# A change to a kernel

A Trainium2 kernel in raw Bass. Each change is traced through the code before it is run; then its result is given, and at the end why.

## The inputs

From the reference program:

~~~python
D_MODEL = 1024
BATCH = 1
SEQ = 256
DEPTH = 2
DEC_BATCH = 8
DEC_SEQ = 1
PAST_LEN = 2048
PAGE_SIZE = 128
PLE_DIM = 256
EPS = 1e-6
ROPE_BASE = 10000.0
CONV_DIM = 512
CONV_WIDTH = 31
CONV_STATE = CONV_WIDTH - 1
RET_HEADS = 4
RET_DK = 128
RET_DV = 256
RET_CHUNK = 128
MLA_HEADS = 8
MLA_Q_LORA = 384
MLA_KV_LORA = 256
MLA_NOPE = 64
MLA_ROPE = 32
MLA_V = 64
MLA_QK = MLA_NOPE + MLA_ROPE
MLA_QBLOCK = 128
D_FF = -(-8 * D_MODEL // (3 * 256)) * 256
IN_SIZES = (2 * CONV_DIM, RET_HEADS * RET_DK, RET_HEADS * RET_DK, RET_HEADS * RET_DV, RET_HEADS * RET_DV,
            MLA_Q_LORA, MLA_KV_LORA, MLA_ROPE, 3 * D_MODEL)
IN_DIM = sum(IN_SIZES)
kernel_name = 'hybrid_conv_retention_mla_decoder_step'
~~~

The reference program's inputs, by name, type and shape:

~~~text
x_prompt: float32 [1, 256, 1024]
x_sample: float32 [8, 1, 1024]
p_prompt: float32 [2, 1, 256, 256]
p_sample: float32 [2, 8, 1, 256]
cache_ckv: float32 [2, 160, 128, 256]
cache_kpe: float32 [2, 160, 128, 32]
state_ret: float32 [2, 8, 4, 128, 256]
state_conv: float32 [2, 8, 30, 512]
page_table: int32 [8, 16]
g_mix: float32 [2, 1024]
w_in: float32 [2, 1024, 7840]
w_dw: float32 [2, 31, 512]
b_dw: float32 [2, 512]
g_cln: float32 [2, 512]
b_cln: float32 [2, 512]
w_conv_out: float32 [2, 512, 1024]
g_rgn: float32 [2, 1024]
w_ret_out: float32 [2, 1024, 1024]
g_qa: float32 [2, 384]
w_uq: float32 [2, 384, 768]
g_qn: float32 [2, 96]
g_kva: float32 [2, 256]
w_uk: float32 [2, 256, 512]
w_uv: float32 [2, 256, 512]
g_kn: float32 [2, 96]
w_mla_out: float32 [2, 512, 1024]
w_out: float32 [2, 1024, 1024]
g_ffn: float32 [2, 1024]
w_gate: float32 [2, 1024, 2816]
w_up: float32 [2, 1024, 2816]
w_down: float32 [2, 2816, 1024]
g_ple: float32 [2, 1024]
w_ple_gate: float32 [2, 1024, 1024]
w_ple_proj: float32 [2, 256, 1024]
~~~

## The kernel

This version passes the check below. Parts that the changes do not touch are left out, as marked.

~~~python
from contextlib import ExitStack
import numpy as np
import concourse.bass as bass
from concourse import mybir
F32 = mybir.dt.float32
F32R = mybir.dt.float32r
I32 = mybir.dt.int32
ALU = mybir.AluOpType
ACT = mybir.ActivationFunctionType
AX = mybir.AxisListType
ds = bass.ds
P = 128
DEPTH, D, TP, NB = 2, 1024, 256, 8
T = TP + NB
KT = D // P
# ... lines 16 to 19 left out
HM, NOPE, ROPE, VD = 8, 64, 32, 64
QK = NOPE + ROPE
QL, KVL = 384, 256
PAST, PAGE = 2048, 128
NT = PAST // PAGE
FF = 2816
FT = FF // P
# ... lines 27 to 31 left out
B0, C0 = {}, {}
NBLK = NCHUNK = 0
for _name, _b, _c in STAGES:
    B0[_name], C0[_name] = NBLK, NCHUNK
    NBLK += _b
    NCHUNK += _c
RING = 4
# ... lines 39 to 48 left out
for _name, _w in (("g_mix", KT), ("g_ffn", KT), ("g_ple", KT), ("w_dw", CT * 32), ("b_dw", CT), ("g_cln", CT),
                  ("b_cln", CT), ("g_rgn", KT), ("g_qa", 3), ("g_kva", 2), ("g_qn", 1), ("g_kn", 1)):
    VEC[_name] = _n
# ... lines 52 to 58 stand in the diff
        base = -(-nc.sbuf_base // 32) * 32
        top = [0]
        names = {}
        def at_offset(name, cols, offset, dt=F32, shape=None):
            names[name] = (offset, cols * 4)
            return nc.alloc_sbuf_tensor_at(name, [P] + (shape or [cols]), dt, offset=base + offset)
        def place(name, shape, dt=F32):
            cols = int(np.prod(shape))
            off = top[0]
            top[0] += -(-cols * 4 // 32) * 32
            return at_offset(name, cols, off, dt, list(shape))
        xT = place("xT", [KT, T])
        h_hi = place("h_hi", [KT, T], F32R)
        h_lo = place("h_lo", [KT, T], F32R)
        w_raw = [place(f"w_raw{r}", [8 * P]) for r in range(RING)]
        w_hi = [place(f"w_hi{r}", [8 * P], F32R) for r in range(RING)]
# ... lines 75 to 78 left out
        pages = place("pages", [NB * NT], I32)
# ... lines 80 to 84 left out
        off_ukt = top[0]
        uk_t = place("uk_t", [HM, 256])
        zt = place("zt", [4, T])
# ... lines 88 to 94 stand in the diff
        qt_hi = place("qt_hi", [NB, 2, HM], F32R)
        qt_lo = place("qt_lo", [NB, 2, HM], F32R)
# ... lines 97 to 105 stand in the diff
        gate = place("gate", [KT, T])
        off_s = top[0]
        s_hi = place("s_hi", [KT, T], F32R)
        s_lo = place("s_lo", [KT, T], F32R)
# ... lines 110 to 115 stand in the diff
        o = off_u
# ... lines 117 to 120 left out
        qk = at_offset("qk", KT * T, o, F32, [KT, T]); o += KT * T * 4
# ... lines 122 to 130 left out
        state = [at_offset(f"state{i}", 1024, off_ukt + 4096 * i, F32, [HR, DV]) for i in range(2)]
# ... lines 132 to 143 stand in the diff
        qa_lo = at_offset("qa_lo", 3 * T, off_s + 3 * T * 4, F32R, [3, T])
        ckvT = at_offset("ckvT", 2 * T, off_s + 6 * T * 4, F32, [2, T])
        km = at_offset("km", HM * T, off_s + 8 * T * 4, F32, [HM, T])
# ... lines 147 to 161 stand in the diff
        assert base + total <= nc.sbuf_usable_end, (base, total, end1, end2, a_end, nc.sbuf_usable_end)
        ctx.enter_context(nc.sbuf_tensor("arena", [P, (base + total - nc.sbuf_base) // 4 + 1], F32))
        bank = [ctx.enter_context(nc.psum_tensor(f"bank{i}", [P, 512], F32)) for i in range(8)]
        DMA = 16
        class Sem:
            def __init__(self, name, per=1, credit=0):
                self.s = ctx.enter_context(nc.semaphore(name))
                self.per, self.credit = per, credit
            def at(self, l, n):
                return l * self.per + (n + self.credit)
        settled = {e: Sem(f"settled_{i}") for i, e in enumerate((nc.sync.engine, nc.gpsimd.engine, nc.tensor.engine, nc.vector.engine))}
        def settle(eng):
            eng.sem_inc(settled[eng.engine].s, 1)
# ... lines 175 to 177 left out
            def one(self):
                self.n += 1
                return 1
# ... lines 181 to 184 left out
        ident = tb("ident", P)
        ones = tb("ones", P)
        tables_loaded = Sem("tables_loaded")
        w_loaded = [Sem(f"w_loaded{r}", 16 * ((NBLK - r + RING - 1) // RING)) for r in range(RING)]
        w_split = Sem("w_split", NBLK, 1)
        w_high = Sem("w_high", NBLK)
        w_begun = Sem("w_begun", NBLK)
        chunk_ready = Sem("chunk_ready", NCHUNK)
        chunk_free = Sem("chunk_free", NCHUNK, 4)
        h_high = Sem("h_high", 3 * KT)
        h_low = Sem("h_low", 3 * KT)
        x_sq = Sem("x_sq", 3 * KT)
        x_sum = Sem("x_sum", 3 * KT)
        x_root = Sem("x_root", 3)
        rstd_ready = Sem("rstd_ready", 3)
        NEXP = 4 + 8 + 24 + FT + 8
        exp_ready = Sem("exp_ready", NEXP)
# ... lines 202 to 242 left out
        gn_root = Sem("gn_root", HR)
# ... lines 244 to 250 stand in the diff
        kvq_sum = Sem("kvq_sum", 2)
# ... lines 252 to 256 left out
        own_stored = Sem("own_stored", 32)
# ... lines 258 to 280 left out
        at_o = Sem("at_o", HM)
# ... lines 282 to 288 stand in the diff
        c_kss = Sem("c_kss", NB)
# ... lines 290 to 308 left out
        t_lat = Sem("t_lat", NB)
        t_fin = Sem("t_fin", NB)
        uvs_ready = Sem("uvs_ready")
        uvs_copied = Sem("uvs_copied")
        mla_high = Sem("mla_high")
        mla_split = Sem("mla_split")
        mix_done = Sem("mix_done", KT)
# ... lines 316 to 321 left out
        p_low = Sem("p_low")
# ... lines 323 to 331 stand in the diff
            sp.dma_start(xT[:, :, :], x_in).then_inc(tables_loaded.s, DMA)
            sp.dma_start(vecs[:, :, :], vec_in).then_inc(tables_loaded.s, DMA)
            sp.dma_start(pages[0:1, :], pages_in).then_inc(tables_loaded.s, DMA)
            sp.wait_ge(tables_loaded.s, 4 * DMA)
            with sp.Fori(0, DEPTH) as l:
# ... lines 337 to 340 left out
                def load_blocks(a, b):
                    whole = (b - a) // RING
                    if whole > 0:
                        with sp.Fori(0, whole) as j:
                            for r in range(RING):
                                load_block(j * RING + (a + r), r, j * RING + (a + r - RING + 1))
                    for n in range(a + whole * RING, b):
                        load_block(n, n % RING, n - RING + 1)
                sp.wait_ge(w_split.s, w_split.at(l, 0))
                sp.dma_start(conv_stage[:, :, :, :], conv_in[ds(l, 1)].rearrange("o p c b w -> (o p) c b w"))\
                    .then_inc(conv_state_loaded.s, DMA)
                for r in range(RING):
                    load_block(r, r, 0)
# ... lines 354 to 360 stand in the diff
                def store_state(b, i):
                    sp.wait_ge(st_new.s, st_new.at(l, b + 1))
                    sp.dma_start(ret_sample_out[ds(l * NB + b, 1)].rearrange("o h d e -> d (o h) e"), state[i][:, :, :])\
                        .then_inc(st_stored[i].s, DMA)
# ... lines 365 to 376 left out
                    sp.wait_ge(st_stored[i].s, st_stored[i].at(l, 64))
# ... lines 378 to 402 stand in the diff
            for i in range(2):
                sp.wait_ge(st_stored[i].s, DEPTH * 64)
            sp.wait_ge(x_final.s, 1)
            sp.dma_start(y_out, xT[:, :, :]).then_inc(y_stored.s, DMA)
            sp.wait_ge(y_stored.s, DMA)
        @block.gpsimd
# ... lines 409 to 432 stand in the diff
            pe.wait_ge(tables_loaded.s, 4 * DMA)
# ... lines 434 to 438 left out
            with pe.Fori(0, DEPTH) as l:
# ... lines 440 to 457 left out
                def stream_chunk(stage, m, kt, rhs, wait_k=None):
                    t0 = m * kt
                    chunk(C0[stage] + m, C0[stage] + m,
                          [(B0[stage] + (t0 + k) // 8, B0[stage] + (t0 + k) // 8, (t0 + k) % 8 * P) for k in range(kt)],
                          rhs, wait_k=wait_k)
                h = (h_hi, h_lo)
                s_ = (s_hi, s_lo)
                def token_sums(w):
                    for k in range(KT):
                        pe.wait_ge(x_sq.s, x_sq.at(l, w * KT + k + 1))
                        mm(bank[4][:, 0:T], ones, et[:, k % 4, :], start=k == 0, stop=k == KT - 1).then_inc(x_sum.s, 1)
                def h_there(w):
                    return lambda k: pe.wait_ge(h_low.s, h_low.at(l, w * KT + k + 1))
                pe.wait_ge(chunk_free.s, chunk_free.at(l, 0))
                token_sums(0)
# ... lines 473 to 593 left out
                for step in range(HM + 3):
# ... lines 595 to 599 left out
                    if 0 <= hd < HM:
# ... lines 601 to 603 left out
                        mm(bank[4 + hd % 2][0:QK, 0:T], rot, qm[0:QK, hd, :], start=True, stop=True).then_inc(uq_rot.s, 1)
# ... lines 605 to 611 stand in the diff
                    if step < HM:
# ... lines 613 to 648 left out
                for hd in range(HM):
# ... lines 650 to 658 left out
                    if hd:
                        pe.wait_ge(at_oc.s, at_oc.at(l, hd))
                    r = slice(hd % 2 * VD, hd % 2 * VD + VD)
# ... lines 662 to 675 stand in the diff
                            pe.wait_ge(c_ktc.s, c_ktc.at(l, b + 1))
                        elif tp >= 2:
                            pe.wait_ge(c_lo.s, c_lo.at(l, b * 8 + (tp - 1)))
# ... lines 679 to 685 stand in the diff
                    for tp in range(NT // 2):
                        if tp + 1 < NT // 2:
                            turn_pair(tp + 1)
                        pe.wait_ge(c_lo.s, c_lo.at(l, b * 8 + (tp + 1)))
                        if tp == 0:
# ... lines 691 to 697 stand in the diff
                            ins = mm(o, kpeT[:, t // 4, :], q_pe[i][:, t % 4, :], start=False, stop=True)
                            if t == NT - 1:
# ... lines 700 to 709 left out
                def tail_step(tail, step):
# ... lines 711 to 717 left out
                    else:
                        pe.wait_ge(t_p.s, t_p.at(l, b + 1))
                        pe.wait_ge(t_l.s, t_l.at(l, b + 1))
# ... lines 721 to 738 stand in the diff
                for hd in range(HM):
# ... lines 740 to 744 left out
                with pe.Fori(0, 2) as i:
                    group("gate_c", i, h)
                pe.wait_ge(mla_split.s, mla_split.at(l, 1))
                for m in range(KT):
                    stream_chunk("mla_out", m, 4, (cv_hi, cv_lo))
                with pe.Fori(0, 2) as i:
                    group("w_out", i, s_, lambda k: pe.wait_ge(mix_low.s, mix_low.at(l, k + 1)))
                token_sums(1)
                with pe.Fori(0, 2 * FT // 4) as i:
                    group("ffn_in", i, h, h_there(1))
# ... lines 755 to 763 left out
        def _(act):
            A = act.activation
            def copy(out, in_, **kw):
                return A(out, in_, ACT.Copy, **kw)
            act.sem_inc(v_copied.s, 1)
# ... lines 769 to 774 stand in the diff
                        copy(h_hi[:, k, :], xT[:, k, :], scale=col(gain, k)).then_inc(h_high.s, 1)
                        if k >= 4:
                            act.wait_ge(x_sum.s, x_sum.at(l, w * KT + k - 3))
# ... lines 778 to 807 stand in the diff
                    copy(v_smp[0:NB, ds(i * 512, 512)], bank[6][0:NB, :]).then_inc(v_copied.s, 1)
# ... lines 809 to 821 left out
                for hd in range(HR):
                    act.wait_ge(ret_o.s, ret_o.at(l, hd + 1))
                    copy(oT[:, 2 * hd:2 * hd + 2, 0:TP], bank[6][:, :].rearrange("p (e t) -> p e t", e=2)).then_inc(ret_oc.s, 1)
                    act.wait_ge(ret_st.s, ret_st.at(l, hd + 1))
# ... lines 826 to 831 stand in the diff
                        act.wait_ge(gn_var.s, gn_var.at(l, hd - 1))
                    e = 2 * (hd % 2)
                    A(et[:, e:e + 2, :], oT[:, 2 * hd:2 * hd + 2, :], ACT.Square).then_inc(gn_sq.s, 1)
# ... lines 835 to 853 left out
# ... lines 854 to 866 stand in the diff
                def head_square(k, buf):
                    if k >= 4:
                        act.wait_ge(hn_done.s, hn_done.at(l, k - 3))
                    A(et[0:QK, k % 4, :], buf, ACT.Square).then_inc(hn_sq.s, 1)
                def head_root(k):
# ... lines 872 to 877 stand in the diff
# ... lines 878 to 909 left out
                for hd in range(HM):
# ... lines 911 to 913 left out
                    copy(ap_t[hd % 2][:, :], bank[6][:, 0:3 * P]).then_inc(at_tc.s, 1)
                    act.wait_ge(at_o.s, at_o.at(l, hd + 1))
                    r = slice(hd % 2 * VD, hd % 2 * VD + VD)
# ... lines 917 to 934 stand in the diff
                        act.wait_ge(c_tr.s, c_tr.at(l, b * 8 + (tp + 1)))
                        copy(ct_hi[tp % 2][:, :, :], bank[4 + tp % 2][:, :].rearrange("p (q k) -> p q k", q=4)).then_inc(c_hi.s, 1)
                    high(0)
                    for tp in range(NT // 2):
                        if tp + 1 < NT // 2:
                            high(tp + 1)
                        for u in range(2):
                            t = 2 * tp + u
                            act.wait_ge(c_kn.s, c_kn.at(l, b * NT + (t + 1)))
                            if t == 0:
                                act.wait_ge(c_kss.s, c_kss.at(l, b + 1))
# ... lines 946 to 951 stand in the diff
                            tail_exp(tail)
                def tail_root(b):
                    act.wait_ge(t_tot.s, t_tot.at(l, b + 1))
                    A(kn_r[:, :, :], kn_r[:, :, :], ACT.Sqrt, scale=1.0 / QK, bias=EPS).then_inc(t_root.s, 1)
                def tail_exp(b):
                    act.wait_ge(t_shift.s, t_shift.at(l, b + 1))
# ... lines 958 to 968 stand in the diff
                copy(oM[:, :, TP:T], bank[4][:, 0:4 * NB].rearrange("p (q b) -> p q b", q=4)).then_inc(uvs_copied.s, 1)
                act.wait_ge(uvs_copied.s, uvs_copied.at(l, 1))
# ... lines 971 to 992 stand in the diff
# ... lines 993 to 997 left out
            tt, stt = v.tensor_tensor, v.scalar_tensor_tensor
            def flat(ap):
# ... lines 1000 to 1006 stand in the diff
                def split_x(w, gain):
                    for k in range(KT):
                        v.wait_ge(h_high.s, h_high.at(l, w * KT + k + 1))
                        stt(h_lo[:, k, :], xT[:, k, :], col(gain, k), h_hi[:, k, :].bitcast(F32), ALU.mult, ALU.subtract)\
                            .then_inc(h_low.s, 1)
                    v.wait_ge(x_root.s, x_root.at(l, w + 1))
                    v.reciprocal(rstd[:, :], rstd[:, :]).then_inc(rstd_ready.s, 1)
                    v.wait_ge(rstd_ready.s, rstd_ready.at(l, w + 1))
# ... lines 1015 to 1162 left out
                        v.tensor_scalar(k_mask[i][0:NB, :], k_smp[0:NB, :], tab[0:NB, ds(b + TAB["ident"], 1)], None, ALU.mult)\
# ... lines 1164 to 1285 left out
                def front(b, i, tail):
                    v.wait_ge(c_ksq.s, c_ksq.at(l, b + 1))
                    v.tensor_reduce(sspe[i][:, :], sq[0][:, :, :].rearrange("p h (a r) -> p (h a) r", r=ROPE), AX.X, ALU.add).then_inc(c_kss.s, 1)
                    def low(tp):
                        v.wait_ge(c_hi.s, c_hi.at(l, b * 8 + (tp + 1)))
                        tt(ct_lo[tp % 2][:, :, :], bank[4 + tp % 2][:, :].rearrange("p (q k) -> p q k", q=4),
                           ct_hi[tp % 2][:, :, :].bitcast(F32), ALU.subtract).then_inc(c_lo.s, 1)
                    low(0)
                    for tp in range(NT // 2):
                        if tp + 1 < NT // 2:
                            low(tp + 1)
                        for u in range(2):
                            t = 2 * tp + u
                            v.wait_ge(c_sq.s, c_sq.at(l, b * NT + (t + 1)))
                            v.tensor_reduce(ssq[i][:, t, :], sq[u][:, :, :], AX.X, ALU.add).then_inc(c_ss.s, 1)
                        if tail is not None and tp in (0, 1, 3, 5, 6, 7):
                            tail_step(tail, (0, 1, 3, 5, 6, 7).index(tp))
                def tail_step(tail, step):
# ... lines 1304 to 1309 left out
                    elif step == 1:
                        v.wait_ge(t_root.s, t_root.at(l, b + 1))
# ... lines 1312 to 1318 stand in the diff
                        v.wait_ge(t_mt.s, t_mt.at(l, b + 1))
                        v.tensor_reduce(small[0:HM, 8:9], bank[2][0:HM, 0:P], AX.X, ALU.max).then_inc(dve_step.s, steps.one())
# ... lines 1321 to 1333 left out
                    else:
                        v.wait_ge(t_lat.s, t_lat.at(l, b + 1))
                        tt(small[:, 56:64], bank[2][:, P + 8:P + 16], small[:, 40:48], ALU.add).then_inc(dve_step.s, steps.one())
                        v.wait_ge(dve_step.s, steps.n)
# ... lines 1338 to 1344 stand in the diff
                            ins = tt(lat[:, c, :, ds(b, 1)].rearrange("p h o -> p (h o)"), small[:, 64 + 8 * c:72 + 8 * c], small[:, 56:64], ALU.mult)
                        ins.then_inc(t_fin.s, 1)
# ... lines 1347 to 1355 stand in the diff
                    tail_step((NB - 1, 1), step)
                v.wait_ge(mla_high.s, mla_high.at(l, 1))
                tt(cv_lo[:, 0:4, :], oM[:, :, :], cv_hi[:, 0:4, :].bitcast(F32), ALU.subtract).then_inc(mla_split.s, 1)
                steps_restart()
                v.wait_ge(mla_split.s, mla_split.at(l, 1))
                settle(v)
                gates("gate_c")
# ... lines 1363 to 1439 left out
def kernel(x_prompt, x_sample, p_prompt, p_sample, cache_ckv, cache_kpe, state_ret, state_conv, page_table,
# ... lines 1441 to 1444 left out
    A = np.asarray
# ... lines 1446 to 1454 left out
    def layer_stream(l):
# ... lines 1456 to 1460 left out
        uq = A(w_uq[l]).reshape(3, P, HM, QK).transpose(1, 2, 0, 3).reshape(P, HM, 3 * QK)
# ... lines 1462 to 1489 left out
    n_phys = cache_ckv.shape[1]
    arrays = {
# ... lines 1492 to 1495 left out
        "uv": np.stack([A(w_uv[l]).reshape(2, P, 512).transpose(1, 0, 2) for l in L]),
# ... lines 1497 to 1504 stand in the diff
    }
# ... lines 1506 to 1522 left out
~~~

## The check

Each version is built for the chip and then run in the instruction-level simulator with its race detector on. The run must end, and the outputs must be finite and agree with the reference within bounds. A version can fail by a data race, a semaphore race, a deadlock, NaN or inf, wrong values, a read of memory that it has not written, or a refusal by the build. The simulator fills memory that was never written with NaN and refuses most reads of bytes that still belong to an earlier tile. The race detector takes semaphore waits and drains, with what follows from them, as order. Queue order serves between TensorE's matmuls and transposes, except in the row-tile case below; on another engine it does not order a compute instruction's write after an earlier compute instruction's read, whatever the distance. It also counts as data races, when nothing orders them, two engines on one PSUM bank and 32-partition quadrant, reads included; two matmuls from different row tiles of one tiling mode into one bank and quadrant; and two Pool instructions in which different Q7 cores both read or both write the same 16 partitions, the cores being counted from each operand's start partition. A wait on an engine's compute instruction covers its earlier compute instructions. Most reads of SBUF or PSUM bytes last written under another tensor's name are refused, padding included.

## Change 1, to the kernel above

~~~diff
--- before.py
+++ after.py
@@ -52,7 +52,7 @@
     _n += _w
 NVEC = _n
 GAMMA = [1.0 - 2.0 ** (-5.0 - h) for h in range(HR)]
-def build(nc, x_in, p_in, stream, uk_in, uv_in, ukt_in, vec_in, tab_in, ckv_in, kpe_in, pages_in, state_in, conv_in,
+def build(nc, x_in, p_in, stream, uk_in, uv_in, ukt_in, vec_in, tab_in, cache_in, pages_in, state_in, conv_in,
           y_out, ckv_out, kpe_out, ret_prompt_out, ret_sample_out, conv_prompt_out, conv_sample_out):
     ctx = ExitStack()
     with ctx:
@@ -88,7 +88,6 @@
         et = place("et", [4, T])
         rstd = place("rstd", [T])
         rsb = place("rsb", [2, T])
-        p_raw = place("p_raw", [2, T])
         kpe_own = place("kpe_own", [T])
         ckv_own = place("ckv_own", [2, NB])
         own = place("own", [HM, NB])
@@ -97,9 +96,9 @@
         qpe4 = place("qpe4", [NB, HM])
         lat = place("lat", [2, HM, NB])
         small = place("small", [96])
-        q_hi = [place(f"q_hi{i}", [2, HM], F32R) for i in range(2)]
-        q_lo = [place(f"q_lo{i}", [2, HM], F32R) for i in range(2)]
-        q_pe = [place(f"q_pe{i}", [4, HM]) for i in range(2)]
+        q_hi = [place(f"q_hi{i}", [2, HM], F32R) for i in range(3)]
+        q_lo = [place(f"q_lo{i}", [2, HM], F32R) for i in range(3)]
+        q_pe = [place(f"q_pe{i}", [4, HM]) for i in range(3)]
         off_mix = top[0]
         mix = place("mix", [KT, T])
         off_g = top[0]
@@ -110,6 +109,7 @@
         off_u = top[0]
         a_hi = at_offset("a_hi", FT * T, off_g, F32R, [FT, T])
         a_lo = at_offset("a_lo", FT * T, off_g + FT * T * 4, F32R, [FT, T])
+        p_raw = at_offset("p_raw", 2 * T, -(-(off_g + 2 * FT * T * 4) // 32) * 32, F32, [2, T])
         p_hi = at_offset("p_hi", 2 * T, off_s, F32R, [2, T])
         p_lo = at_offset("p_lo", 2 * T, off_s + 2 * T * 4, F32R, [2, T])
         yconv = at_offset("yconv", CT * T, off_mix, F32, [CT, T])
@@ -132,12 +132,20 @@
         sT = [at_offset(f"sT{i}", 384, off_ukh + 1536 * i, F32, [384]) for i in range(2)]
         k_mask = [at_offset(f"k_mask{i}", 512, off_ukh + 3072 + 2048 * i, F32, [512]) for i in range(2)]
         ret_stage = at_offset("ret_stage", 1024, names["zt"][0], F32, [HR, DV])
-        ckv = [at_offset(f"ckv{i}", NT * KVL, off_u + 16384 * i, F32, [NT, KVL]) for i in range(2)]
-        kpe = [at_offset(f"kpe{i}", NT * ROPE, off_u + 32768 + 2048 * i, F32, [NT, ROPE]) for i in range(2)]
-        o = off_u + 36864
+        KV = KVL + ROPE
+        cache = [at_offset(f"cache{i}", NT * KV, (off_u, off_u + NT * KV * 4, off_g)[i], F32, [NT, KV]) for i in range(3)]
+        o = off_u + 2 * NT * KV * 4
         vm = at_offset("vm", 2 * 512, o, F32, [2, 512])
-        sq = [at_offset(f"sq{i}", 512, o + 2048 * i, F32, [HM, 64]) for i in range(2)]
-        end2 = o + 4096
+        sq = [at_offset(f"sq{i}", 512, names["et"][0] + 2048 * i, F32, [HM, 64]) for i in range(2)]
+        o += 4096
+        ssq = [at_offset(f"ssq{i}", NT * HM, o + 512 * i, F32, [NT, HM]) for i in range(3)]
+        sspe = [at_offset(f"sspe{i}", NT, o + 1536 + 64 * i, F32, [NT]) for i in range(3)]
+        kn_r = at_offset("kn_r", NT * HM, o + 1728, F32, [NT, HM])
+        sc = at_offset("sc", NT * HM, o + 2240, F32, [NT, HM])
+        pr = at_offset("pr", NT * HM, o + 2752, F32, [NT, HM])
+        kpeT = at_offset("kpeT", 512, o - 4096, F32, [4, P])
+        kpe_n = at_offset("kpe_n", 512, o - 2048, F32, [NT, ROPE])
+        end2 = o + 3264
         qm = at_offset("qm", HM * T, off_g, F32, [HM, T])
         sqg = at_offset("sqg", 5 * T, off_g, F32, [5, T])
         qa_hi = at_offset("qa_hi", 3 * T, off_s, F32R, [3, T])
@@ -147,15 +155,8 @@
         ap_s = [at_offset(f"ap_s{i}", 384, off_ukh + 1536 * i, F32, [384]) for i in range(2)]
         ap_t = [at_offset(f"ap_t{i}", 384, off_ukh + 3072 + 1536 * i, F32, [384]) for i in range(2)]
         oM = at_offset("oM", 4 * T, names["zt"][0], F32, [4, T])
-        ct_hi = [at_offset(f"ct_hi{i}", 512, off_s + 4096 * i, F32R, [4, P]) for i in range(2)]
-        ct_lo = [at_offset(f"ct_lo{i}", 512, off_s + 4096 * i + 2048, F32R, [4, P]) for i in range(2)]
-        kpeT = at_offset("kpeT", 512, off_s + 8192, F32, [4, P])
-        o = off_g
-        ssq = [at_offset(f"ssq{i}", NT * HM, o + 512 * i, F32, [NT, HM]) for i in range(2)]
-        sspe = [at_offset(f"sspe{i}", NT, o + 1024 + 64 * i, F32, [NT]) for i in range(2)]
-        kn_r = at_offset("kn_r", NT * HM, o + 1152, F32, [NT, HM])
-        sc = at_offset("sc", NT * HM, o + 1664, F32, [NT, HM])
-        pr = at_offset("pr", NT * HM, o + 2176, F32, [NT, HM])
+        ct_hi = [at_offset(f"ct_hi{i}", 512, off_ukt + 4096 * i, F32R, [4, P]) for i in range(2)]
+        ct_lo = [at_offset(f"ct_lo{i}", 512, off_ukt + 4096 * i + 2048, F32R, [4, P]) for i in range(2)]
         cv_hi, cv_lo = s_hi, s_lo
         a_end = off_g + 2 * FT * T * 4
         total = max(end1, end2, a_end)
@@ -244,7 +245,8 @@
         gn_y = Sem("gn_y", HR)
         gn_high = Sem("gn_high", HR)
         gn_low = Sem("gn_low", HR)
-        mla_w_loaded = Sem("mla_w_loaded", 48)
+        mla_w_loaded = Sem("mla_w_loaded", 32)
+        p_loaded = Sem("p_loaded", 16)
         ukt_loaded = Sem("ukt_loaded", 16)
         kvq_act = Sem("kvq_act", 5)
         qa_low = Sem("qa_low")
@@ -282,7 +284,8 @@
         at_oc = Sem("at_oc", HM)
         uk_high = Sem("uk_high")
         uk_low = Sem("uk_low")
-        ck_loaded = [Sem(f"ck_loaded{i}", 4 * 32 * NT) for i in range(2)]
+        ck_loaded = [Sem(f"ck_loaded{i}", 16 * NT * ((NB - i + 2) // 3)) for i in range(3)]
+        c_kst = Sem("c_kst", NB)
         c_kt = Sem("c_kt", NB)
         c_ktc = Sem("c_ktc", NB)
         c_ksq = Sem("c_ksq", NB)
@@ -323,9 +326,11 @@
         x_final = Sem("x_final")
         dve_step = Sem("dve_step")
         y_stored = Sem("y_stored", 16)
+        SCORES = (6, 7, 3)
         block = ctx.enter_context(nc.Block())
         CUT_RET = (B0["conv_out"] + RING) // RING * RING
         CUT_CACHE = (B0["gate_c"] + RING) // RING * RING
+        CUT_P = B0["ffn_in"] // RING * RING + RING
         @block.sync
         def _(sp):
             sp.dma_start(tab[:, :], tab_in).then_inc(tables_loaded.s, DMA)
@@ -354,7 +359,6 @@
                 load_blocks(RING, CUT_RET)
                 sp.dma_start(uk[:, :, :], uk_in[ds(l, 1)].rearrange("o p c n -> (o p) c n")).then_inc(mla_w_loaded.s, DMA)
                 sp.dma_start(uv[:, :, :], uv_in[ds(l, 1)].rearrange("o p c n -> (o p) c n")).then_inc(mla_w_loaded.s, DMA)
-                sp.dma_start(p_raw[:, :, :], p_in[ds(l, 1)].rearrange("o p c n -> (o p) c n")).then_inc(mla_w_loaded.s, DMA)
                 def load_state(b, i):
                     sp.dma_start(state[i][:, :, :], state_in[ds(l * NB + b, 1)].rearrange("o h d e -> d (o h) e"))\
                         .then_inc(st_loaded[i].s, DMA)
@@ -378,25 +382,32 @@
                 sp.wait_ge(st_o.s, st_o.at(l, NB))
                 sp.dma_start(uk_t[0:NOPE, :, :], ukt_in[ds(l, 1)].rearrange("o p c n -> (o p) c n")).then_inc(ukt_loaded.s, DMA)
                 load_blocks(CUT_RET, CUT_CACHE)
+                n_phys = cache_in.shape[0] // DEPTH
                 def load_cache(b, i):
-                    for t in range(NT):
-                        page = sp.value_load(pages[0:1, ds(b * NT + t, 1)], min_val=0, max_val=ckv_in.shape[0] // DEPTH - 1)
-                        src = page + l * (ckv_in.shape[0] // DEPTH)
-                        sp.dma_start(ckv[i][:, t, :], ckv_in[ds(src, 1)].rearrange("o p c -> (o p) c")).then_inc(ck_loaded[i].s, DMA)
-                        sp.dma_start(kpe[i][:, t, :], kpe_in[ds(src, 1)].rearrange("o p c -> (o p) c")).then_inc(ck_loaded[i].s, DMA)
+                    with sp.Fori(0, NT // 4) as g:
+                        for u in range(4):
+                            page = sp.value_load(pages[0:1, ds(g * 4 + (b * NT + u), 1)], min_val=0, max_val=n_phys - 1)
+                            sp.dma_start(cache[i][:, ds(g * 4 + u, 1), :].rearrange("p t c -> p (t c)"),
+                                         cache_in[ds(page + l * n_phys, 1)].rearrange("o p c -> (o p) c")).then_inc(ck_loaded[i].s, DMA)
                 sp.wait_ge(gn_low.s, gn_low.at(l, HR))
                 sp.wait_ge(gn_high.s, gn_high.at(l, HR))
                 sp.wait_ge(ret_stored.s, ret_stored.at(l, DMA))
                 settle(sp)
-                for i in range(2):
-                    load_cache(i, i)
-                with sp.Fori(0, NB // 2 - 1) as j:
-                    for i in range(2):
-                        sp.wait_ge(t_lat.s, t_lat.at(l, j * 2 + (i + 1)))
-                        sp.wait_ge(c_ksq.s, c_ksq.at(l, j * 2 + (i + 1)))
-                        settle(sp)
-                        load_cache(j * 2 + (i + 2), i)
-                load_blocks(CUT_CACHE, NBLK)
+                load_cache(0, 0)
+                load_cache(1, 1)
+                sp.wait_ge(at_oc.s, at_oc.at(l, HM))
+                sp.wait_ge(own_stored.s, own_stored.at(l, 32))
+                settle(sp)
+                load_cache(2, 2)
+                for b in range(3, NB):
+                    sp.wait_ge(t_lat.s, t_lat.at(l, b - 2))
+                    sp.wait_ge(c_ksq.s, c_ksq.at(l, b - 2))
+                    settle(sp)
+                    load_cache(b, b % 3)
+                load_blocks(CUT_CACHE, CUT_P)
+                sp.wait_ge(t_fin.s, t_fin.at(l, NB))
+                sp.dma_start(p_raw[:, :, :], p_in[ds(l, 1)].rearrange("o p c n -> (o p) c n")).then_inc(p_loaded.s, DMA)
+                load_blocks(CUT_P, NBLK)
             sp.wait_ge(conv_stored.s, DEPTH * 32)
             sp.wait_ge(ret_stored.s, DEPTH * DMA)
             sp.wait_ge(own_stored.s, DEPTH * 32)
@@ -409,24 +420,15 @@
         def _(pool):
             pool.sem_inc(w_split.s, 1)
             with pool.Fori(0, DEPTH) as l:
-                def cut(n, turn, r):
-                    ld = w_loaded[r]
-                    pool.wait_ge(ld.s, turn * DMA + ld.at(l, DMA))
-                    settle(pool)
-                    pool.tensor_copy(w_hi[r][:, :], w_raw[r][:, :]).then_inc(w_high.s, 1)
+                def cut_low(n, r):
                     pool.wait_ge(w_high.s, w_high.at(l, n + 1))
                     pool.tensor_tensor(w_lo[r][:, :], w_raw[r][:, :], w_hi[r][:, :].bitcast(F32), ALU.subtract)\
                         .then_inc(w_split.s, 1)
-                pool.wait_ge(chunk_free.s, chunk_free.at(l, 0))
-                for r in range(RING):
-                    cut(r, 0, r)
-                with pool.Fori(1, NBLK // RING) as j:
+                with pool.Fori(0, NBLK // RING) as j:
                     for r in range(RING):
-                        pool.wait_ge(w_begun.s, w_begun.at(l, j * RING + (r - RING + 2)))
-                        cut(j * RING + r, j, r)
+                        cut_low(j * RING + r, r)
                 for n in range(NBLK // RING * RING, NBLK):
-                    pool.wait_ge(w_begun.s, w_begun.at(l, n - RING + 2))
-                    cut(n, n // RING, n % RING)
+                    cut_low(n, n % RING)
         @block.tensor
         def _(pe):
             mm = pe.matmul
@@ -605,7 +607,7 @@
                     hd = step - 3
                     if hd >= 0:
                         head_sum(hd, bank[6 + hd % 2])
-                pe.wait_ge(mla_w_loaded.s, mla_w_loaded.at(l, 48))
+                pe.wait_ge(mla_w_loaded.s, mla_w_loaded.at(l, 32))
                 pe.wait_ge(q_roped.s, q_roped.at(l, HM))
                 pe.wait_ge(ckv_ready.s, ckv_ready.at(l, 1))
                 for step in range(HM + 2):
@@ -662,14 +664,14 @@
                     mm(bank[7][r, 0:TP], vm[:, 0, hd * VD:hd * VD + VD], ap_t[hd % 2][:, 0:TP], start=True, stop=False)
                     mm(bank[7][r, P:TP], vm[:, 1, hd * VD:hd * VD + VD], ap_t[hd % 2][:, TP:TP + P], start=False, stop=True)\
                         .then_inc(at_o.s, 1)
-                def front(b, i, tail):
+                def front(b, i, tail, turn):
                     ck = ck_loaded[i]
-                    turn = b // 2 if isinstance(b, int) else tail[2]
-                    pe.wait_ge(ck.s, turn * (32 * NT) + ck.at(l, 32 * NT))
+                    pe.wait_ge(ck.s, ck.at(l, (turn + 1) * (DMA * NT)))
+                    pe.wait_ge(c_kst.s, c_kst.at(l, b + 1))
                     if tail is not None:
                         pe.wait_ge(c_lo.s, c_lo.at(l, b * 8))
                     for g in range(4):
-                        ins = pe.transpose(bank[5][:, g * P:g * P + P], kpe[i][:, 4 * g:4 * g + 4, :].rearrange("p t r -> p (t r)"), ident)
+                        ins = pe.transpose(bank[5][:, g * P:g * P + P], kpe_n[:, 4 * g:4 * g + 4, :].rearrange("p t r -> p (t r)"), ident)
                     ins.then_inc(c_kt.s, 1)
                     def turn_pair(tp):
                         if tp == 1:
@@ -679,7 +681,7 @@
                         for u in range(2):
                             for c in range(2):
                                 q = 2 * u + c
-                                ins = pe.transpose(bank[4 + tp % 2][:, q * P:q * P + P], ckv[i][:, 2 * tp + u, c * P:c * P + P], ident)
+                                ins = pe.transpose(bank[4 + tp % 2][:, q * P:q * P + P], cache[i][:, 2 * tp + u, c * P:c * P + P], ident)
                         ins.then_inc(c_tr.s, 1)
                     turn_pair(0)
                     pe.wait_ge(c_q.s, c_q.at(l, b + 1))
@@ -691,7 +693,7 @@
                             pe.wait_ge(c_ktc.s, c_ktc.at(l, b + 1))
                         for u in range(2):
                             t = 2 * tp + u
-                            o = bank[6 + i][:, t * HM:t * HM + HM]
+                            o = bank[SCORES[i]][:, t * HM:t * HM + HM]
                             for c in range(2):
                                 q = 2 * u + c
                                 three(o, (ct_hi[tp % 2][:, q, :], ct_lo[tp % 2][:, q, :]), (q_hi[i][:, c, :], q_lo[i][:, c, :]), c == 0, False)
@@ -721,18 +723,18 @@
                         mm(bank[2][:, P + 8:P + 16], ones, small[:, 48:56], start=True, stop=True)
                         for c in range(2):
                             for t in range(NT):
-                                ins = mm(bank[3][:, c * HM:c * HM + HM], ckv[i][:, t, c * P:c * P + P], pr[:, t, :],
+                                ins = mm(bank[2][:, P + 16 + c * HM:P + 24 + c * HM], cache[i][:, t, c * P:c * P + P], pr[:, t, :],
                                          start=t == 0, stop=t == NT - 1)
                         ins.then_inc(t_lat.s, 1)
                 pe.wait_ge(chunk_free.s, chunk_free.at(l, C0["gate_c"]))
                 pe.wait_ge(at_tc.s, at_tc.at(l, HM))
                 pe.wait_ge(at_oc.s, at_oc.at(l, HM))
                 pe.wait_ge(uk_low.s, uk_low.at(l, 1))
-                front(0, 0, None)
-                with pe.Fori(0, NB // 2 - 1) as j:
-                    front(j * 2 + 1, 1, (j * 2, 0, j))
-                    front(j * 2 + 2, 0, (j * 2 + 1, 1, j + 1))
-                front(NB - 1, 1, (NB - 2, 0, NB // 2 - 1))
+                front(0, 0, None, 0)
+                with pe.Fori(0, 2) as j:
+                    for u in range(3):
+                        front(j * 3 + (u + 1), (u + 1) % 3, (j * 3 + u, u), j + (u + 1) // 3)
+                front(NB - 1, 1, (NB - 2, 0), 2)
                 for step in range(3):
                     tail_step((NB - 1, 1), step)
                 pe.wait_ge(t_fin.s, t_fin.at(l, NB))
@@ -769,6 +771,13 @@
             act.wait_ge(tables_loaded.s, 4 * DMA)
             act.wait_ge(q_pe_zeroed.s, 1)
             with act.Fori(0, DEPTH) as l:
+                def cut(j, n_static):
+                    r = n_static % RING
+                    if n_static >= RING:
+                        act.wait_ge(w_begun.s, w_begun.at(l, j * RING + (n_static - RING + 2)))
+                    ld = w_loaded[r]
+                    act.wait_ge(ld.s, ld.at(l, j * DMA + (n_static // RING + 1) * DMA))
+                    copy(w_hi[r][:, :], w_raw[r][:, :]).then_inc(w_high.s, 1)
                 def split_x(w, gain, there):
                     for k in range(KT):
                         there(k)
@@ -778,30 +787,40 @@
                         A(et[:, k % 4, :], xT[:, k, :], ACT.Square).then_inc(x_sq.s, 1)
                     act.wait_ge(x_sum.s, x_sum.at(l, (w + 1) * KT))
                     A(rstd[:, :], bank[4][:, 0:T], ACT.Sqrt, scale=1.0 / D, bias=EPS).then_inc(x_root.s, 1)
-                def exps(stage, i, slots):
+                def exps(stage, i, slots, cuts=True):
                     for r in slots:
+                        if cuts:
+                            cut(i, B0[stage] + r + 3)
                         act.wait_ge(chunk_free.s, chunk_free.at(l, i * 4 + (C0[stage] + r + 1)))
                         A(et[:, r, :], zt[:, r, :], ACT.Exp, scale=-1.0).then_inc(exp_ready.s, 1)
                 act.wait_ge(vec_ready.s, vec_ready.at(l, 1))
-                split_x(0, "g_mix", lambda k: None)
+                act.wait_ge(chunk_free.s, chunk_free.at(l, 0))
+                split_x(0, "g_mix", lambda k: cut(0, k) if k < 3 else None)
                 act.wait_ge(conv_state_loaded.s, conv_state_loaded.at(l, DMA))
                 copy(u_smp[:, :, :, 0:30], conv_stage[:, :, :, :]).then_inc(conv_state_placed.s, 1)
                 for c in range(CT):
                     ins = A(yconv[:, c, :], tb("rope_c", T), ACT.Identity, scale=0.0, bias=col("b_dw", c))
                 ins.then_inc(conv_biased.s, 1)
                 with act.Fori(0, 2) as i:
-                    exps("glu", i, (1, 3))
+                    for r in (1, 3):
+                        cut(i, B0["glu"] + r + 2)
+                        exps("glu", i, (r,))
                 act.wait_ge(u_ready.s, u_ready.at(l, 1))
                 copy(conv_new[:, :, :, :], u_smp[:, :, :, 1:31]).then_inc(conv_new_ready.s, 1)
                 act.wait_ge(conv_new_ready.s, conv_new_ready.at(l, 1))
                 act.dma_start(conv_sample_out[ds(l, 1)].rearrange("o p c b w -> (o p) c b w"), conv_new[:, :, :, :]).then_inc(conv_stored.s, DMA)
                 act.dma_start(conv_prompt_out[ds(l, 1)].rearrange("o p c w -> (o p) c w"), u_ext[:, :, TP:TP + 30]).then_inc(conv_stored.s, DMA)
+                with act.Fori(0, 2) as i:
+                    for r in range(4):
+                        cut(i, B0["qk"] + r + 3)
                 act.wait_ge(k_turned.s, k_turned.at(l, 1))
                 for hd in range(HR):
                     for c in range(2):
                         copy(k_nat[:, c, hd * P:hd * P + P], bank[4 + c][:, hd * P:hd * P + P], scale=tb("kdec", 1, c * HR + hd))
                 copy(k_smp[0:NB, :], bank[6][0:NB, :]).then_inc(k_copied.s, 1)
                 with act.Fori(0, 2) as i:
+                    for r in range(4):
+                        cut(i, B0["v"] + r + 3)
                     act.wait_ge(v_turned.s, v_turned.at(l, i + 1))
                     for c in range(2):
                         copy(v_nat[:, c, ds(i * 512, 512)], bank[4 + c][:, :])
@@ -826,6 +845,8 @@
                     copy(ret_stage[:, hd, :], bank[7][:, 0:DV]).then_inc(ret_stc.s, 1)
                 act.wait_ge(ret_stc.s, ret_stc.at(l, HR))
                 act.dma_start(ret_prompt_out[ds(l, 1)].rearrange("o h d e -> d (o h) e"), ret_stage[:, :, :]).then_inc(ret_stored.s, DMA)
+                for n in range(B0["conv_out"], B0["gate_b"]):
+                    cut(0, n + 3)
                 def gn_square(hd):
                     act.wait_ge(gn_c.s, gn_c.at(l, hd + 1))
                     if hd >= 2:
@@ -854,13 +875,18 @@
                 gn_hi(3)
                 with act.Fori(0, 2) as i:
                     exps("gate_b", i, range(4))
+                with act.Fori(0, 2) as i:
+                    for r in range(4):
+                        cut(i, B0["ret_out"] + r + 3)
                 for m in range(5):
+                    cut(0, B0["kvq"] + m + 3)
                     act.wait_ge(chunk_free.s, chunk_free.at(l, C0["kvq"] + m + 1))
                     z = zt[:, (0, 1, 2, 3, 0)[m], :]
                     ins = A(sqg[:, m, :], z, ACT.Square)
                     if m < 3:
                         ins = copy(qa_hi[:, m, :], z, scale=col("g_qa", m))
                     ins.then_inc(kvq_act.s, 1)
+                cut(0, B0["kvq"] + 5 + 3)
                 for n, width in enumerate((QL, KVL)):
                     act.wait_ge(kvq_sum.s, kvq_sum.at(l, n + 1))
                     A(rsb[:, n, :], bank[4 + n][:, 0:T], ACT.Sqrt, scale=1.0 / width, bias=EPS).then_inc(kvq_root.s, 1)
@@ -872,6 +898,8 @@
                     act.wait_ge(hn_sum.s, hn_sum.at(l, k + 1))
                     A(et[0:QK, k % 4, :], bank[6 + k % 2][0:QK, 0:T], ACT.Sqrt, scale=1.0 / QK, bias=EPS).then_inc(hn_root.s, 1)
                 for step in range(HM + 2):
+                    if step in (0, 3, 6):
+                        cut(0, B0["uq"] + step // 3 + 3)
                     if step < HM:
                         act.wait_ge(q_roped.s, q_roped.at(l, step + 1))
                         head_square(step, qm[0:QK, step, :])
@@ -917,18 +945,22 @@
                     copy(oM[r, hd // 2, 0:TP], bank[7][r, 0:TP]).then_inc(at_oc.s, 1)
                 act.wait_ge(own_stored.s, own_stored.at(l, 32))
                 copy(uk_hi[:, :, :], uk[:, :, :]).then_inc(uk_high.s, 1)
-                def front(b, i, tail, turn):
+                def gather_rope(b, i, turn):
+                    ck = ck_loaded[i]
+                    act.wait_ge(ck.s, ck.at(l, (turn + 1) * (DMA * NT)))
+                    if not isinstance(b, int) or b:
+                        act.wait_ge(c_ksq.s, c_ksq.at(l, b))
+                    copy(kpe_n[:, :, :], cache[i][:, :, KVL:KV]).then_inc(c_kst.s, 1)
+                def front(b, i, tail, follows):
                     copy(q_hi[i][:, :, :], qt_hi[:, ds(b, 1)].rearrange("p o c h -> p (o c) h").bitcast(F32))
                     copy(q_lo[i][:, :, :], qt_lo[:, ds(b, 1)].rearrange("p o c h -> p (o c) h").bitcast(F32))
                     for r in range(4):
                         rows = slice(r * ROPE, r * ROPE + ROPE)
                         ins = copy(q_pe[i][rows, r, :], qpe4[rows, ds(b, 1), :].rearrange("p o h -> p (o h)"))
                     ins.then_inc(c_q.s, 1)
-                    ck = ck_loaded[i]
-                    act.wait_ge(ck.s, turn * (32 * NT) + ck.at(l, 32 * NT))
                     if tail is not None:
                         act.wait_ge(c_ss.s, c_ss.at(l, b * NT))
-                    A(sq[0][:, :, :].rearrange("p h n -> p (h n)"), kpe[i][:, :, :].rearrange("p t r -> p (t r)"), ACT.Square).then_inc(c_ksq.s, 1)
+                    A(sq[0][:, :, :].rearrange("p h n -> p (h n)"), kpe_n[:, :, :].rearrange("p t r -> p (t r)"), ACT.Square).then_inc(c_ksq.s, 1)
                     act.wait_ge(c_kt.s, c_kt.at(l, b + 1))
                     copy(kpeT[:, :, :], bank[5][:, :].rearrange("p (g k) -> p g k", g=4)).then_inc(c_ktc.s, 1)
                     def high(tp):
@@ -946,6 +978,8 @@
                             elif t >= 2 or tail is not None:
                                 act.wait_ge(c_ss.s, c_ss.at(l, b * NT + (t - 1)))
                             A(sq[u][:, :, :], bank[u][:, :].rearrange("p (h n) -> p h n", h=HM), ACT.Square).then_inc(c_sq.s, 1)
+                        if tp == 4 and follows is not None:
+                            gather_rope(b + 1, (i + 1) % 3, follows)
                         if tail is not None and tp == 0:
                             tail_root(tail)
                         if tail is not None and tp == 5:
@@ -958,11 +992,12 @@
                     A(pr[:, :, :], sc[:, :, :], ACT.Exp, scale=ATT_SCALE)
                     A(small[:, 40:48], small[:, 32:40], ACT.Exp, scale=ATT_SCALE).then_inc(t_p.s, 1)
                 act.wait_ge(qt_low.s, qt_low.at(l, 1))
+                gather_rope(0, 0, 0)
                 front(0, 0, None, 0)
-                with act.Fori(0, NB // 2 - 1) as j:
-                    front(j * 2 + 1, 1, j * 2, j)
-                    front(j * 2 + 2, 0, j * 2 + 1, j + 1)
-                front(NB - 1, 1, NB - 2, NB // 2 - 1)
+                with act.Fori(0, 2) as j:
+                    for u in range(3):
+                        front(j * 3 + (u + 1), (u + 1) % 3, j * 3 + u, j + (u + 2) // 3)
+                front(NB - 1, 1, NB - 2, None)
                 tail_root(NB - 1)
                 tail_exp(NB - 1)
                 act.wait_ge(uvs_ready.s, uvs_ready.at(l, 1))
@@ -971,22 +1006,36 @@
                 copy(cv_hi[:, 0:4, :], oM[:, :, :]).then_inc(mla_high.s, 1)
                 with act.Fori(0, 2) as i:
                     exps("gate_c", i, range(4))
-                act.wait_ge(mix_done.s, mix_done.at(l, KT))
                 for k in range(KT):
+                    if k % 2 == 0:
+                        cut(0, B0["mla_out"] + k // 2 + 3)
+                    act.wait_ge(mix_done.s, mix_done.at(l, k + 1))
                     copy(s_hi[:, k, :], mix[:, k, :]).then_inc(mix_high.s, 1)
-                split_x(1, "g_ffn", lambda k: act.wait_ge(chunk_free.s, chunk_free.at(l, C0["w_out"] + k + 1)))
+                def out_there(k):
+                    cut(0, B0["w_out"] + k + 3)
+                    act.wait_ge(chunk_free.s, chunk_free.at(l, C0["w_out"] + k + 1))
+                split_x(1, "g_ffn", out_there)
                 with act.Fori(0, 2 * FT // 4) as i:
                     exps("ffn_in", i, (0,))
                     for u in range(2):
+                        cut(i, B0["ffn_in"] + 2 * u + 1 + 3)
                         act.wait_ge(ffn_a.s, ffn_a.at(l, i * 2 + (u + 1)))
                         copy(a_hi[:, ds(i * 2 + u, 1), :].rearrange("p o t -> p (o t)"), zt[:, 2 * u, :]).then_inc(ffn_high.s, 1)
                         if u == 0:
                             exps("ffn_in", i, (2,))
-                split_x(2, "g_ple", lambda k: act.wait_ge(chunk_free.s, chunk_free.at(l, C0["ffn_out"] + k + 1)))
-                act.wait_ge(mla_w_loaded.s, mla_w_loaded.at(l, 48))
+                def down_there(m):
+                    for n in range(-(-m * FT // 8), -(-(m + 1) * FT // 8)):
+                        cut(0, B0["ffn_out"] + n + 3)
+                    act.wait_ge(chunk_free.s, chunk_free.at(l, C0["ffn_out"] + m + 1))
+                split_x(2, "g_ple", down_there)
+                act.wait_ge(p_loaded.s, p_loaded.at(l, DMA))
                 copy(p_hi[:, :, :], p_raw[:, :, :]).then_inc(p_high.s, 1)
-                with act.Fori(0, 2) as i:
-                    exps("ple_gate", i, range(4))
+                for r in range(KT):
+                    n = B0["ple_gate"] + r + 3
+                    if n < NBLK:
+                        cut(0, n)
+                    act.wait_ge(chunk_free.s, chunk_free.at(l, C0["ple_gate"] + r + 1))
+                    A(et[:, r % 4, :], zt[:, r % 4, :], ACT.Exp, scale=-1.0).then_inc(exp_ready.s, 1)
         @block.vector
         def _(v):
             steps = Steps()
@@ -1000,7 +1049,7 @@
                 return ap.rearrange("p o t -> p (o t)")
             v.wait_ge(tables_loaded.s, 4 * DMA)
             v.sem_inc(chunk_free.s, 4)
-            for i in range(2):
+            for i in range(3):
                 ins = v.memset(q_pe[i][:, :, :], 0.0)
             ins.then_inc(q_pe_zeroed.s, 1)
             with v.Fori(0, DEPTH) as l:
@@ -1312,7 +1361,7 @@
                         v.reciprocal(kn_r[:, :, :], kn_r[:, :, :]).then_inc(dve_step.s, steps.one())
                         v.wait_ge(dve_step.s, steps.n)
                         v.wait_ge(c_sc.s, c_sc.at(l, b + 1))
-                        tt(sc[:, :, :], bank[6 + i][:, 0:NT * HM].rearrange("p (t h) -> p t h", t=NT), kn_r[:, :, :], ALU.mult).then_inc(dve_step.s, steps.one())
+                        tt(sc[:, :, :], bank[SCORES[i]][:, 0:NT * HM].rearrange("p (t h) -> p t h", t=NT), kn_r[:, :, :], ALU.mult).then_inc(dve_step.s, steps.one())
                         v.wait_ge(dve_step.s, steps.n)
                         v.tensor_reduce(small[:, 0:8], sc[:, :, :].rearrange("p t h -> p h t"), AX.X, ALU.max).then_inc(t_mx.s, 1)
                     elif step == 2:
@@ -1338,7 +1387,7 @@
                         v.reciprocal(small[:, 56:64], small[:, 56:64]).then_inc(dve_step.s, steps.one())
                         v.wait_ge(dve_step.s, steps.n)
                         for c in range(2):
-                            stt(small[:, 64 + 8 * c:72 + 8 * c], small[:, 40:48], ckv_own[:, c, ds(b, 1)], bank[3][:, c * HM:c * HM + HM],
+                            stt(small[:, 64 + 8 * c:72 + 8 * c], small[:, 40:48], ckv_own[:, c, ds(b, 1)], bank[2][:, P + 16 + c * HM:P + 24 + c * HM],
                                       ALU.mult, ALU.add).then_inc(dve_step.s, steps.one())
                         v.wait_ge(dve_step.s, steps.n)
                         for c in range(2):
@@ -1347,9 +1396,9 @@
                 steps_restart()
                 front(0, 0, None)
                 steps_restart()
-                with v.Fori(0, NB // 2 - 1) as j:
-                    front(j * 2 + 1, 1, (j * 2, 0))
-                    front(j * 2 + 2, 0, (j * 2 + 1, 1))
+                with v.Fori(0, 2) as j:
+                    for u in range(3):
+                        front(j * 3 + (u + 1), (u + 1) % 3, (j * 3 + u, u))
                     steps_restart()
                 front(NB - 1, 1, (NB - 2, 0))
                 for step in range(6):
@@ -1497,8 +1546,7 @@
         "ukt": np.stack([A(w_uk[l]).reshape(KVL, HM, NOPE).transpose(2, 1, 0) for l in L]),
         "vec": np.stack([vectors(l) for l in L]).transpose(1, 0, 2),
         "tab": constants(),
-        "ckv": A(cache_ckv).reshape(DEPTH * n_phys, PAGE, KVL),
-        "kpe": A(cache_kpe).reshape(DEPTH * n_phys, PAGE, ROPE),
+        "cache": np.concatenate([A(cache_ckv), A(cache_kpe)], 3).reshape(DEPTH * n_phys, PAGE, KVL + ROPE),
         "pages": A(page_table).reshape(1, NB * NT),
         "state": A(state_ret).reshape(DEPTH * NB, HR, DK, DV),
         "conv": A(state_conv).reshape(DEPTH, NB, TAPS - 1, CT, P).transpose(0, 4, 3, 1, 2),
~~~

### Trace

1. The hunks in order.
 - `build` takes `cache_in` in place of `ckv_in` and `kpe_in`.
 - `p_raw` moves to `off_g + 2*FT*T*4`. `q_hi/q_lo/q_pe` become three deep.
 - `cache[0..2]` (18432 bytes each) sit at `off_u`, `off_u+18432` and `off_g`. `sq` moves onto `et`, `ct_hi/ct_lo` onto `off_ukt`, and `ssq`, `kn_r`, `sc`, `pr`, `kpeT`, `kpe_n` behind `vm` or on it.
 - Semaphores: `mla_w_loaded` 32, new `p_loaded` and `c_kst`, three `ck_loaded`; `SCORES = (6, 7, 3)`, `CUT_P`.
 - SP: cache loads in three slots, `p_raw` loaded late.
 - Pool: the high copy and its waits go; `cut_low` remains.
 - PE: `front` gets `turn`, transposes `kpe_n`, scores go to `SCORES[i]`, latents to bank 2.
 - ACT: `cut` is spread over the stages; `gather_rope` is added; the `mix_done` wait moves inside its loop; the ple exponentials are unrolled.
 - Vector: three `q_pe` memsets, the new score bank, latent columns in bank 2, three-way loop. Host: ckv and kpe are concatenated.

2. Slots and counts. `ck_loaded` per layer is 16*16*((NB-i+2)//3): 3, 3, 2 loads, matching b=0,3,6; 1,4,7; 2,5. PE runs b=1 (slot 1, turn 0), b=2 (2, 0), b=3 (0, 1), then 4 (1, 1), 5 (2, 1), 6 (0, 2), and `front(NB - 1, 1, ..., 2)`. ACT's `j + (u + 2) // 3` gives turns 0, 1, 1 for b+1 = 2, 3, 4 and 1, 2, 2 for 5, 6, 7. The counts agree.

3. Does the three-slot cache block itself? The load of b=3 waits `t_lat` 1 and `c_ksq` 1. The tail of 0 runs inside front(1), and ACT wants b=3 at tp 4 of front(2). No cycle. Overwriting slot 0 is covered: `t_lat` 1 follows PE's last read of slot 0, and `c_ksq` 1 follows ACT's gather from it.

4. `kpe_n`. The write for b+1 waits `c_ksq.at(l, b + 1)`, the Square of b; PE's transposes were covered by the earlier `c_kt` wait. Reads: PE waits `c_kst`. ACT's own Square for b>=1 waits `c_ss.at(l, b * NT)`, which follows a `c_sq` issued after the gather. For b=0, though, `gather_rope(0, 0, 0)` is followed by six copies and then by the Square of `kpe_n`, with no wait between. The Trainium skill's VectorE page measures stale reads between adjacent same-engine instructions and says that one intervening DVE op removes it; for ScalarE at distance six it does not say. This stays a possible race.

5. Weight order in ACT. Start: 0, 1, 2. glu: i=0 gives 3, 4, 5, 6; i=1 gives 7 to 10. Each later stage up to ffn_out cuts B0+3 onward, one for each block. Where `n_static >= RING`, `cut(n)` waits for `w_begun` n-2, so block n-3 has begun and slot n-4 is finished. ffn_in per trip: +3, +4, +5, +6. `down_there` covers 22 blocks in steps ceil(22m/8). The list of stages is left out; the sizes suggest gate_c at block 69.

6. Could a cut before attention want a block that SP has not yet issued? The uq cuts reach gate_c+2 = 71. With gate_c at 69, `CUT_CACHE` = 73//4*4 = 72, so block 71 is issued before the cache loads. The same sum for conv_out at 40 gives 44 against cuts through 42. At uq step 3 block uq+1 must have begun, which PE reaches with chunk 3; at step 6 uq+2 begins with chunk 6. No deadlock is visible.

7. Pool's `cut_low` waits `w_high`. Where `n_static >= RING`, ACT overwrites `w_hi[r]` at n only after PE began n-3, which followed Pool's split of that block, hence of n-4; block 7, cut as `cut(1, 3)`, follows the `chunk_free` wait for chunk 3 in the trip before. In layer 1 the first cuts follow `chunk_free.at(l, 0)`. Closed.

8. PSUM. Latents take bank 2 columns 144 to 159, after `mm(bank[2][:, P + 8:P + 16]...)`; Vector reads both after `t_lat`. The start flag clears only bits, and each group is complete before the next starts. Bank 3 holds scores for b=2 and 5; PE waited `chunk_free` at gate_c before attention and `t_fin` after it.

9. Space and aliases. `sq` takes 4096 of `et`'s 4224 bytes, and ACT's first write follows `qt_low`. `end2` falls from `off_u`+45056 to `off_u`+44224. `p_raw` ends at `off_g`+48576, below `end2` (about `off_g`+69568), and is loaded after `t_fin`. `cache[2]` covers `gate`, `s_hi` and part of `s_lo`; its load waits `at_oc` and `own_stored`, and ACT's write of `cv_hi` follows `uvs_copied`.

10. The mla_out stage. Before, `act.wait_ge(mix_done.s, mix_done.at(l, KT))` stood before all eight copies. Now each k does `act.wait_ge(mix_done.s, mix_done.at(l, k + 1))` and then `copy(s_hi[:, k, :], mix[:, k, :])`. Who still uses `s_hi`? The line `cv_hi, cv_lo = s_hi, s_lo` makes it the moving operand of `stream_chunk("mla_out", m, 4, (cv_hi, cv_lo))` for m=0..7, each reading k-tiles 0 to 3.

11. By hand: k=0. ACT cuts mla_out+3 (PE has begun mla_out+0), then waits for one `mix_done`, so chunk 0 has been consumed. It then writes `s_hi[:, 0, :]`. PE chunk 1 and later still read `cv_hi[:, 0, :]`. Chunks 6 and 7 use tiles 24 to 31, that is block mla_out+3, which this very trip cut. Nothing makes the copy wait for their matmuls. At k=2 the only added wait is for block mla_out+1 to begin; k=1 and k=3 add none. Tiles 0 to 3 are all overwritten while chunks up to 7 remain. At k=7 the order would hold, but tile 7 is not among those read.

12. Could `mix_done` come only after all chunks? Its increments are left out, but it is a `Sem` of KT and chunk banks are only four deep, so Vector must consume chunks before PE can finish. An accumulation into `mix` per chunk is what the count fits. The removed wait on KT was the one covering the last chunk's reads.

13. Weighing. The cache ring, bank moves and cut order close on the printed lines. The b=0 `kpe_n` read is a possible race. The strong fault is ACT's write of `s_hi` tiles 0 to 3 against TensorE's reads of the same bytes as `cv_hi`: an unordered write after read on two engines. Wrong values could accompany it, but the race detector should report it first. The forecast is a data race.

Verdict before the run: it fails with a data race (chance of passing: 6 in 100).

### Result

The version failed with a data race.

~~~text
RaceCondition: Single-core race (core 0)
READ(kpe_n_139) without proper synchronization with prior op WRITE(kpe_n_139) which is Activation instruction #264, but this READ is only synchronized with Activation instructions through #261.
Prior Instruction I-8278 : ACT Activation wait:S[ck_loaded0]>=R[Activation_tmp_8275] out=[dt.float32@kpe_n_139_set:[[512, 128], [1, 512]]] in=[dt.float32@cache0_123_set+256:[[4608, 128], [288, 16], [1, 32]], 0, 1, 0] func=ActivationFunctionType.Copy  update:S[c_kst]++1
Current Instruction I-8285 : ACT Activation out=[dt.float32@sq0_127_set:[[512, 128], [1, 512]]] in=[dt.float32@kpe_n_139_set:[[512, 128], [1, 512]], 0, 1, 0] func=ActivationFunctionType.Square  update:S[c_ksq]++1
~~~

## Trying a fix

Step 4 left this fault possible: ACT #264 is the `c_kst` copy for b=0, and the Square reads `kpe_n` covered only through #261. A `c_kst` wait supplies completion. Steps 10 to 12 found the analogous missing `mix_done` wait, mended here with its cuts kept ahead.

~~~diff
--- before.py
+++ after.py
@@ -961,4 +961,5 @@
                     if tail is not None:
                         act.wait_ge(c_ss.s, c_ss.at(l, b * NT))
+                    act.wait_ge(c_kst.s, c_kst.at(l, b + 1))
                     A(sq[0][:, :, :].rearrange("p h n -> p (h n)"), kpe_n[:, :, :].rearrange("p t r -> p (t r)"), ACT.Square).then_inc(c_ksq.s, 1)
                     act.wait_ge(c_kt.s, c_kt.at(l, b + 1))
@@ -1007,8 +1008,8 @@
                 with act.Fori(0, 2) as i:
                     exps("gate_c", i, range(4))
+                for n in range(KT // 2):
+                    cut(0, B0["mla_out"] + n + 3)
+                act.wait_ge(mix_done.s, mix_done.at(l, KT))
                 for k in range(KT):
-                    if k % 2 == 0:
-                        cut(0, B0["mla_out"] + k // 2 + 3)
-                    act.wait_ge(mix_done.s, mix_done.at(l, k + 1))
                     copy(s_hi[:, k, :], mix[:, k, :]).then_inc(mix_high.s, 1)
                 def out_there(k):
~~~

The gather of b raises `c_kst` to b+1 before the Square, so the wait orders the read and cannot block. Four cuts reach mla_out+6 before the full `mix_done` wait; the first supplies the block for chunks 6 and 7, so PE can finish before `s_hi` is overwritten. No count or space changes. The left-out reads under the moved tensors remain the main risk, likely small but able to hide another race. Chance of passing: 72 in 100.

The patched version deadlocked.

~~~text
DeadlockException: Deadlock detected!
simulate(): machine quiescent with 42 timeline(s) still parked — deadlock:
  core 0 I-13873: parked on SemWait { wait: SyncWait { sync_type: semaphore, id: 109, ant_name: Some("w_split"), wait_mode: sem_ge_reg, wait_value: None, wait_reg: Some("SP_tmp_1566") }, receive_overhead_ns: 0 }
  core 0 I-13879: parked on DeviceAcquire { device: Engine { engine: Pool, component: WAIT_STAGE }, role: OTHER, parts: DeviceParts { mask: 65535, mode: 0 } }
  core 0 I-14553: parked on SemWait { wait: SyncWait { sync_type: semaphore, id: 112, ant_name: Some("chunk_ready"), wait_mode: sem_ge_reg, wait_value: None, wait_reg: Some("DVE_tmp_13447") }, receive_overhead_ns: 11 }
[cut]
~~~

### A second try, on top of the first

The `kpe_n` race is gone; a deadlock it hid shows. In the visible part SP waits for `w_split`, Vector for `chunk_ready`, and Pool's stage is held; the rest is cut. They fit `split_x(2, ...)`: at k=4 `down_there` has cut only n=0 to 13, blocks through ffn_out+16. ACT then waits for `x_sum`, whose `token_sums(2)` likely follows all of ffn_out on PE, as in `w_out`. Chunk 6 (tiles 132 to 153) needs block +17 at tile 136, which ACT would cut only at k=5. All 22 blocks must be cut before that wait. At m=4 the loop can run to `FT`. The same wait in `split_x(1, ...)` is safe: k=4 cuts w_out+7, its last block.

~~~diff
--- before.py
+++ after.py
@@ -1026,6 +1026,7 @@
                             exps("ffn_in", i, (2,))
                 def down_there(m):
-                    for n in range(-(-m * FT // 8), -(-(m + 1) * FT // 8)):
-                        cut(0, B0["ffn_out"] + n + 3)
+                    if m <= 4:
+                        for n in range(-(-m * FT // 8), FT if m == 4 else -(-(m + 1) * FT // 8)):
+                            cut(0, B0["ffn_out"] + n + 3)
                     act.wait_ge(chunk_free.s, chunk_free.at(l, C0["ffn_out"] + m + 1))
                 split_x(2, "g_ple", down_there)
~~~

At m=4 ACT cuts +14 to +24 before any `x_sum` wait. Each cut needs only a block three earlier to have begun, and PE can begin +21 because Vector likely consumes ffn_out chunks without ACT. The set and order of cuts stay the same, so counts hold. What remains is the left-out order of the last two stages and second-layer reuse of moved buffers, neither of which has yet been shown to pass. Chance of passing: 75 in 100.

The patched version passed the check.

The run confirms that the two tries' patches together pass; it was not run on a chip. The `kpe_n` wait and the cuts at m=4 cure the two reported faults. The `mix_done` hunk was not tested alone. It gives up copying `mix` while `mla_out` runs, as the `FT` bound gives up cuts spread over m=5 to 7; a loop before `split_x(2, ...)` may serve too, but was not run. The place of `token_sums(2)` and `w_out`'s block count were inferred, since the lines that give them are left out. The printed part of the deadlock message shows no wait of ACT, so the deadlock's cause is inferred as well; that a patch which only moves cuts earlier ended it bears it out. "Each cut needs only a block three earlier" is false: `cut` also waits for `w_loaded`.

## Why change 1 failed

The rule is the check's: semaphore waits and drains, with what follows from them, make order, and among compute instructions queue order serves only between TensorE's matmuls and transposes, except for two from different row tiles of one tiling mode into one bank and quadrant. Before the change the Square read `kpe[i]` after `act.wait_ge(ck.s, ...)` on its loading DMA. With the gather on ACT itself, the b=0 trip had no such wait, since `tail` is None.

The deadlock has its own rule: an engine must not wait for a result that needs its own later instruction. Before the change Pool made the high parts, so ACT's wait for `x_sum` held back no weights. With `cut` in ACT's stream, it did.

Whether a chip would read stale data at the gather is unclear. The Trainium skill's VectorE page reports stale same-engine reads, a ScalarE accumulator case included, for consecutive operations, and says that one intervening DVE op removes the hazard measured there. Here six ScalarE copies intervene.

The trace in hindsight. The fault ranked first was not the reported one; step 4 had that one and left it as "a possible race". Under the stated check it is certain for b=0.

Step 13 is false twice. The cut order does not "close on the printed lines", as the deadlock shows. Of the `s_hi` race it says that the race detector "should report it first", but the detector stopped at `kpe_n`, in attention, before `mla_out`.

Step 9 is false: "`end2` falls from `off_u`+45056". The old value is 36864+4096 = 40960, so it rises to 44224.

Step 5 counted the cuts of `down_there` but did not set them against the `x_sum` wait in `split_x`, so the deadlock was missed. Steps 5 and 6 guessed the stage list.

Step 11's "k=1 and k=3 add none" leaves out that each k waits for `mix_done` at k+1; chunks after k can still remain. Step 12 guessed at the left-out `mix_done` increments. The `s_hi` overlap of steps 10 and 11 is likely real, but was not run alone; the patched version waits for `mix_done` at KT before any copy.

To carry over. When an operand formerly written by an awaited DMA becomes the output of a copy on the engine that reads it, look for a semaphore wait or a drain that orders the read after the copy, in the first trip too, where `tail is not None` waits are skipped. When work moves onto another engine, check each wait already there against what that work must supply.
